# A change to a kernel

A Trainium2 kernel in raw Bass. Each change is traced through the code before it is run; then its result is given, and at the end why.

## The inputs

From the reference program:

~~~python
D_MODEL = 2048
BATCH = 1
SEQ = 256
DEPTH = 1
HEAD_DIM = 64
N_MIX_HEADS = D_MODEL // HEAD_DIM
A_HEADS = 3 * N_MIX_HEADS // 8
B_GROUPS = N_MIX_HEADS // 4
C_HEADS = N_MIX_HEADS - A_HEADS - B_GROUPS
A_WIDTH = A_HEADS * HEAD_DIM
B_WIDTH = B_GROUPS * HEAD_DIM
C_WIDTH = C_HEADS * HEAD_DIM
D_MIX = A_WIDTH + B_WIDTH + C_WIDTH
DILATED_PATTERNS = ((128, 1), (512, 4), (2048, 16))
BLOCK = 128
REL_BUCKETS = 32
REL_MAX_DISTANCE = 2048
CHUNK = 128
W_LORA = 64
A_LORA = 64
G_LORA = 256
C_LORA = W_LORA + A_LORA + G_LORA
C_IN_COLS = 3 * C_WIDTH + C_LORA
RWKV_GN_EPS = 64e-5
MEM_TOKENS = 256
MEM_HEADS = 4
MEM_HEAD_DIM = 128
MEM_INNER = MEM_HEADS * MEM_HEAD_DIM
D_FF = 5632
CONV_WIDTH = 3
IN_COLS = 3 * A_WIDTH + 2 * B_WIDTH + C_IN_COLS
NORM_EPS = 1e-6
NEG_INF = -1e30
DEPTH_2 = 2
HEAD_DIM_2 = 128
WINDOW = 128
RMS_EPS = 1e-6
NEG_INF_2 = -1e30
SWA_HEADS = 8
SWA_KV_HEADS = 2
SWA_WIDTH = SWA_HEADS * HEAD_DIM_2
SWA_KV_WIDTH = SWA_KV_HEADS * HEAD_DIM_2
def setup_inputs(seed=0):
    out = dict(first_inputs(seed))
    for name, value in second_inputs(seed + 1).items():
        if name != "x":
            out[name + "_2"] = value
    return out
def setup_inputs(seed=0):
    import zlib
    import numpy as np
    out = dict(_drawn_inputs(seed))
    spreads = {}
    factors = {'rwkv_a0': 3.366,
     'rwkv_k_k': 8.0,
     'rwkv_ln_bias': 8.0,
     'ffn_conv_b': 7.701,
     'norm_g_2': 8.0,
     'swa_sink_2': 8.0,
     'mla_q_norm_2': 8.0,
     'mla_w_uq_2': 3.237,
     'mla_kv_norm_2': 8.0,
     'diff_lambda_2': 2.766,
     'diff_subln_2': 8.0,
     'final_norm_2': 2.865}
    for name, (base, spread) in spreads.items():
        noise = np.random.default_rng([zlib.crc32(name.encode()), seed]).standard_normal(out[name].shape)
        drawn = base * np.exp(spread * noise) if base else spread * noise
        out[name] = jnp.asarray(drawn.astype(out[name].dtype))
    for name, factor in factors.items():
        out[name] = (out[name] * factor).astype(out[name].dtype)
    return out
~~~

## The kernel

This version passes the check below. Parts that the changes do not touch are left out, as marked.

~~~python
from contextlib import ExitStack
import math
import numpy as np
import concourse.bass as bass
from concourse import mybir
F32 = mybir.dt.float32
F32R = mybir.dt.float32r
I32 = mybir.dt.int32
ALU = mybir.AluOpType
ACT = mybir.ActivationFunctionType
AX = mybir.AxisListType
P = 128
S = 256
TB = S // P
D = 2048
KB = D // P
HD = 64
A_H, B_G, C_H = 12, 8, 12
A_W, B_W, C_W = A_H * HD, B_G * HD, C_H * HD
# ... lines 20 to 28 left out
LAYERS = 2
# ... lines 30 to 53 left out
        self.pe1, self.act1, self.dve1, self.pool1 = chain.n
    def __getitem__(self, name):
        return self.value[name]
class Stage:
# ... lines 58 to 60 left out
        self.n_cols, self.units, self.kb, self.n = n_cols, units, kb, kb * n_cols
# ... lines 62 to 68 left out
    def unit(self, g):
        return self.U + self.units * g
    def parity(self, g):
# ... lines 72 to 88 left out
def lanes_of(n_lanes, lengths):
    left, jobs, nxt = [0] * n_lanes, [[] for _ in range(n_lanes)], 0
# ... lines 91 to 99 left out
def hybrid_two_blocks(nc, I, out):
    with ExitStack() as ctx:
# ... lines 102 to 107 left out
        h_hi, h_lo = h_both[:, 0], h_both[:, 1]
# ... lines 109 to 111 left out
        w_hi = sb("w_hi", [P, 2, 2048], F32R)
        w_lo = sb("w_lo", [P, 2, 2048], F32R)
# ... lines 114 to 116 left out
        arena = sb("arena", [P, ARENA])
# ... lines 118 to 125 left out
        PS = ctx.enter_context(nc.psum_tensor("PS", [P, 8, 512], F32))
# ... lines 127 to 134 left out
        def sp_(at, *dims):
            return view(spare, at, dims)
        def rw(at, *dims):
            return view(raw_flat, at, dims)
        def ar(at, *dims):
            return view(arena, at, dims)
        def sd(at, *dims):
            return view(side, at, dims)
# ... lines 143 to 153 left out
        CAT = 12032
# ... lines 155 to 179 left out
        hi_made, lo_made, unit_used, act_evac, dve_evac, squared, gained = (
# ... lines 181 to 214 left out
        ST2 = []
        for layer in range(LAYERS):
# ... lines 217 to 225 left out
        class Group:
            def __init__(self, st, c, i=None):
                self.st, self.c, self.i = st, c, i
                self.parity = st.parity(c)
                if st.wide is not None:
                    self.bank = st.wide_bank(c)
                self.first = st.unit(c)
                self.g = self.plus(2, c)
            def plus(self, by, k):
                return k if self.i is None else self.i * by + k
            def unit(self, k):
                return self.plus(2 * self.st.units, self.first + k)
            def slot_filled(self, j):
                return self.plus(8 * self.st.units, 16 * ((self.first + j) // 4 + 1))
            def number(self, k):
                return self.plus(2, self.st.G + self.c + k)
        def end_of(st):
            return Group(st, st.groups - 1)
        def load_units(sp, q, first=0, end=None):
            st = q.st
            for j in range(first, end or st.units):
                slot = (q.first + j) % 4
# ... lines 248 to 254 left out
                sp.dma_start(dst, src).then_inc(landed[slot], 16)
# ... lines 256 to 258 left out
        def split_hi(act, q, j):
            st, slot = q.st, (q.first + j) % 4
            if st is ST_UP:
                act.wait_ge(right_landed[slot], q.plus(32, 16 * (q.c + 1)))
            act.wait_ge(landed[slot], q.slot_filled(j))
            if q.first + j >= 2:
                act.wait_ge(unit_used, q.unit(j - 1))
            act.activation(w_hi[:, slot % 2, :st.n], raw[:, slot, :st.n], ACT.Copy).then_inc(hi_made, 1)
        def split_lo(dve, q, j):
            st, slot = q.st, (q.first + j) % 4
            dve.wait_ge(hi_made, q.unit(j + 1))
            dve.tensor_tensor(w_lo[:, slot % 2, :st.n], raw[:, slot, :st.n], w_hi[:, slot % 2, :st.n].bitcast(F32),
                              ALU.subtract).then_inc(lo_made, 1)
        def evac_scalar(act, q):
            act.wait_ge(unit_used, q.unit(q.st.units))
            q.st.scalar_evac(act, q)
        def evac_vector(dve, q):
            dve.wait_ge(unit_used, q.unit(q.st.units))
            q.st.vector_evac(dve, q)
        def group_scalar(act, q, before=None, made=0):
# ... lines 279 to 289 left out
        def group_vector(dve, q, before=None, made=0, between=iter(())):
# ... lines 291 to 321 left out
        def products_scalar(act, st, before=None, made=0, more=False, opening=None, ahead=None, ends=True):
# ... lines 323 to 329 left out
        def products_vector(dve, st, before=None, made=0, more=False, opening=None, ahead=None, scale=iter(())):
# ... lines 331 to 341 left out
        def three_pass(pe, ps, l_hi, l_lo, r_hi, r_lo, start, stop, skip=False):
            pe.matmul(ps, l_hi, r_hi, start=start, stop=False, skip_group_check=skip)
            pe.matmul(ps, l_hi, r_lo, start=False, stop=False, skip_group_check=skip)
            return pe.matmul(ps, l_lo, r_hi, start=False, stop=stop, skip_group_check=skip)
        def multiply(pe, q, j, row=None, ready=None):
            st, bank, slot = q.st, (2 * q.parity, 2 * q.parity + 1), (q.first + j) % 2
            if j == 0 and st.G + q.c >= 2:
                late = 0 if st.wide == 0 and q.c == 0 and q.i is None else -1
                pe.wait_ge(act_evac, q.number(late))
                pe.wait_ge(dve_evac, q.number(late))
            pe.wait_ge(lo_made, q.unit(j + 1))
            if ready:
                ready()
            wh = w_hi[:, slot, :st.n].rearrange("p (k n) -> p k n", k=st.kb)
            wl = w_lo[:, slot, :st.n].rearrange("p (k n) -> p k n", k=st.kb)
            end = st.units * st.kb - 1
            last = None
            if st.tok:
                c0, n = st.tok
                at_once = bool(st.ch)
                for t in range(TB):
                    for k in range(st.kb):
                        kk = j * st.kb + k
                        o = PS[:, bank[1], t * n:(t + 1) * n] if at_once else PS[:, bank[t], :n]
                        hi, lo = st.left(kk) if st.left else (h_hi[:, kk, :], h_lo[:, kk, :])
# ... lines 367 to 371 left out
            if st.wide is not None:
                c0, n = st.ch
                for c in range(n // P):
# ... lines 375 to 380 left out
                    for k in range(st.kb):
                        kk = j * st.kb + k
                        pe.matmul(sums, wh[:, k, cs], h_both[:, :, kk, :], start=kk == 0, stop=False, skip_group_check=True)
                    for k in range(st.kb):
                        kk = j * st.kb + k
                        last = pe.matmul(sums[:, 0, :], wl[:, k, cs], h_hi[:, kk, :], start=False, stop=kk == end,
                                         skip_group_check=True)
            elif st.ch:
                c0, n = st.ch
                for c in range(n // P):
                    for k in range(st.kb):
                        kk = j * st.kb + k
                        o = PS[:, bank[c // 2], (c % 2) * S:(c % 2 + 1) * S]
                        cs = slice(c0 + c * P, c0 + (c + 1) * P)
# ... lines 395 to 400 stand in the diff
            for g in range(1 if opening else 0, st.groups):
                for j in range(st.units):
                    multiply(pe, Group(st, g), j, row if g == 1 and j == 0 else None)
                    yield
        def size(ap):
            return int(np.prod(ap.shape[1:]))
        def plain_evac(st, dst_a, dst_b):
            def scalar(act, q):
                d = dst_a(q.g)
                act.activation(d, PS[:, 2 * q.parity, :size(d)], ACT.Copy).then_inc(act_evac, 1)
            def vector(dve, q):
                d = dst_b(q.g)
                dve.tensor_copy(d, PS[:, 2 * q.parity + 1, :size(d)]).then_inc(dve_evac, 1)
            st.scalar_evac, st.vector_evac = scalar, vector
        def scaled_evac(st, dst_a, dst_b, scale):
            def scalar(act, q):
                d = dst_a(q.g)
                act.wait_ge(scale.pool, scale["rstd"])
                act.activation(d, PS[:, 2 * q.parity, :size(d)], ACT.Copy, scale=scale.rstd[:, 0:1]).then_inc(act_evac, 1)
            def vector(dve, q):
                d = dst_b(q.g)
                dve.wait_ge(scale.pool, scale["rstd"])
                dve.tensor_scalar(d, PS[:, 2 * q.parity + 1, :size(d)], scale.rstd[:, 1:2], None, ALU.mult)\
                   .then_inc(dve_evac, 1)
            st.scalar_evac, st.vector_evac = scalar, vector
        def scaled_to_channels(st, at, blk0, scale):
            def half(g, b):
                return blocks_in(arena[:, bass.ds(g * 1024 + (at + blk0 * S + 512 * b), 512)], 2)
            def scalar(act, q):
                act.activation(half(q.g, 0), blocks_in(PS[:, 2 * q.parity, :], 2), ACT.Copy).then_inc(act_evac, 1)
            def vector(dve, q):
# ... lines 432 to 434 left out
                dve.wait_ge(act_evac, q.number(1))
                dve.tensor_tensor(half(q.g, 0), half(q.g, 0), row, ALU.mult).then_inc(dve_evac, 1)
# ... lines 437 to 447 left out
        def scaled_wide_evac(st, dst, scale):
# ... lines 449 to 451 left out
            def scalar(act, q):
                act.activation(blocks_in(dst(q.g), n), wide_sums(q, 0, 0, n), ACT.Copy).then_inc(act_evac, 1)
            def vector(dve, q):
                d = blocks_in(dst(q.g), n)
                dve.wait_ge(act_evac, q.number(1))
# ... lines 457 to 459 left out
                dve.tensor_tensor(d, d, scale.row.unsqueeze(1).to_broadcast([P, n, S]), ALU.mult).then_inc(dve_evac, 1)
            st.scalar_evac, st.vector_evac = scalar, vector
        def wide_evac(st, dst):
            n = st.ch[1] // P
            def scalar(act, q):
                act.activation(blocks_in(dst(q.g), n), wide_sums(q, 0, 0, n), ACT.Copy).then_inc(act_evac, 1)
            def vector(dve, q):
                d = blocks_in(dst(q.g), n)
                dve.wait_ge(act_evac, q.number(1))
                dve.tensor_tensor(d, d, wide_sums(q, 1, 0, n), ALU.add).then_inc(dve_evac, 1)
# ... lines 470 to 476 left out
        def bc_scalar(act, q):
            act.activation(ar(Z_C, 512), PS[:, 2 * q.parity, :], ACT.Copy).then_inc(act_evac, 1)
        def bc_vector(dve, q):
            dve.tensor_copy(z_b[:, :, 768:1024], PS[:, 2 * q.parity + 1, :].rearrange("p (t n) -> p t n", t=TB))\
               .then_inc(dve_evac, 1)
# ... lines 482 to 484 left out
        def vb_scalar(act, q):
            bank = PS[:, 2 * q.parity, :]
            act.activation(z_v[:, 0, 512:768], bank[:, 0:256], ACT.Copy)
            act.activation(z_b[:, 0, 0:256], bank[:, 256:512], ACT.Copy).then_inc(act_evac, 1)
        def vb_vector(dve, q):
            bank = PS[:, 2 * q.parity + 1, :]
            dve.tensor_copy(z_v[:, 1, 512:768], bank[:, 0:256])
            dve.tensor_copy(z_b[:, 1, 0:256], bank[:, 256:512]).then_inc(dve_evac, 1)
# ... lines 493 to 497 left out
        def sandwich(st, ssq4, sums0):
# ... lines 499 to 502 left out
            def scalar(act, q):
                bank = PS[:, 2 * q.parity, :]
                act.activation(chunk(squares, 0, q.g), bank, ACT.Square, accum_out=ssq4[:, 0, bass.ds(q.g, 1)])
                act.activation(chunk(cat, 0, q.g), bank, ACT.Copy).then_inc(act_evac, 1)
            def vector(dve, q):
                bank = PS[:, 2 * q.parity + 1, :]
                dve.tensor_tensor(chunk(y, 1, q.g), bank, ga(q.g), ALU.mult)
                dve.tensor_copy(chunk(cat, 1, q.g), bank).then_inc(dve_evac, 1)
            def scalar_end(act, q):
                act.wait_ge(dve_evac, q.number(1))
                act.activation(chunk(squares, 1, q.g), chunk(cat, 1, q.g), ACT.Square,
                               accum_out=ssq4[:, 1, bass.ds(q.g, 1)]).then_inc(squared, 1)
            def vector_end(dve, q):
                dve.wait_ge(act_evac, q.number(1))
                dve.tensor_tensor(chunk(y, 0, q.g), chunk(cat, 0, q.g), ga(q.g), ALU.mult).then_inc(gained, 1)
            def scalar_last(act, q):
                act.wait_ge(first_rows, st.early)
                scalar(act, q)
                act.wait_ge(unit_used, q.unit(q.st.units))
# ... lines 522 to 525 left out
            def vector_rest(dve):
                q = end_of(st)
                dve.tensor_tensor(chunk(y, 1, q.g), PS[:, 2 * q.parity + 1, :], ga(q.g), ALU.mult).then_inc(dve_evac, 1)
                dve.wait_ge(dve_evac, q.number(1))
            st.scalar_evac, st.vector_evac, st.scalar_end, st.vector_end = scalar, vector, scalar_end, vector_end
            st.scalar_last, st.vector_last, st.vector_rest = scalar_last, vector_last, vector_rest
        def sandwich_in_place(st, ssq4, sums0):
# ... lines 533 to 536 left out
            def scalar(act, q):
                bank = PS[:, 2 * q.parity, :]
                act.activation(chunk(0, q.g), bank, ACT.Copy)
                act.activation(ar(FF_JUNK, 512), bank, ACT.Square, accum_out=ssq4[:, 0, bass.ds(q.g, 1)])\
                   .then_inc(act_evac, 1)
# ... lines 542 to 638 left out
        def quarters_ready(add):
            def ready(pe, k):
                if k % 4 == 0:
                    pe.wait_ge(add.dve, add[f"x{k // 4}"])
# ... lines 643 to 717 left out
        def turn_pair_tensor(pe, j, n, block, ready=None):
# ... lines 719 to 723 left out
            for k in (2 * n, 2 * n + 1):
                for t in range(TB):
                    at = ((k % 2) * 2 + t) * P
# ... lines 727 to 749 left out
        def opening_tensor(pe, st, j, block, ready=None):
# ... lines 751 to 759 left out
        def opening_scalar(act, st, j, gain=None, rows=iter(()), made=1):
# ... lines 761 to 772 left out
        def opening_vector(dve, st, j, gain=None, rows=iter(()), made=1):
# ... lines 774 to 785 left out
        def unscaled_opening_scalar(act, st, j, gain, squares=iter(()), made=1):
# ... lines 787 to 803 left out
        def unscaled_opening_vector(dve, st, j, gain, quarters=iter(()), made=1):
# ... lines 805 to 819 left out
        def rows_ready(nj):
            def ready(pe, k):
                if k in (0, 4, 8):
                    pe.wait_ge(nj.act, nj[f"a{k // 4}"])
                    pe.wait_ge(nj.dve, nj[f"b{k // 4}"])
# ... lines 825 to 829 left out
        def add_vector(dve, j, ssq, y=y):
# ... lines 831 to 844 left out
        def prepare_tensor(pe):
# ... lines 846 to 849 left out
            for n in range(CB // 2):
# ... lines 851 to 854 left out
                for k in range(2):
                    for t_ in range(TB):
                        at = (t_ * 2 + k) * P
# ... lines 858 to 875 left out
        def prepare_vector(dve):
            for n, k0 in enumerate(SHIFTS):
                diff, z = ar(CAT + (A_W + B_W) * (n % 2), 3, S), zc[:, k0:k0 + 3, :]
# ... lines 879 to 1037 left out
        def lane_of(name, banks, mem, mats, rr, sa, s1, solve, le):
            at_, first = mem
            return dict(name=name, chain=Chain(new, name), banks=banks, mats=mats, kk=at_(first, S), a=at_(first + S, S),
                        bt=at_(first + 2 * S, S), R=rr[0](rr[1], 2, P), SA=sa[0](sa[1], 2, P), S1=s1[0](s1[1], P),
                        X=solve[0](solve[1], 4, P), XT=solve[0](solve[1] + 512, 4, P),
                        U=solve[0](solve[1] + 1024, 4, P), L=le[0](le[1], S), E=le[0](le[1] + S, S),
# ... lines 1044 to 1072 left out
        def own(bank, c=0):
# ... lines 1074 to 1076 left out
        def block_views(j):
            lane, b = j.lane, j.b
            U = lane["U"]
            return (lane, *lane["banks"], zc[:, b, :], zc[:, CB + b, :], U[:, 0:2, :].rearrange("p i t -> p (i t)"),
                    U[:, 2:4, :].rearrange("p i t -> p (i t)"), slice(b * P, (b + 1) * P))
        def recur_tensor(pe, j):
            lane, A, B, r, k, u0, u1, bs = block_views(j)
            mats, X, XT, U, a, kk, bt = (lane[n] for n in ("mats", "X", "XT", "U", "a", "kk", "bt"))
# ... lines 1085 to 1189 left out
        def recur_scalar(act, j):
            lane, A, B, r, k, u0, u1, bs = block_views(j)
            XT, a, kk, bt, L, E = (lane[n] for n in ("XT", "a", "kk", "bt", "L", "E"))
# ... lines 1193 to 1248 left out
        def recur_vector(dve, j):
            lane, A, B, r, k, u0, u1, bs = block_views(j)
            mats, X, XT, U, a, kk, L, E = (lane[n] for n in ("mats", "X", "XT", "U", "a", "kk", "L", "E"))
# ... lines 1252 to 1351 left out
        def finish_tensor(pe, j, made, bank, at=0):
# ... lines 1353 to 1374 left out
        def finish_vector(dve, j, made, bank, mean, var, sq, vb_, at0=0, gates_made=None):
# ... lines 1376 to 1440 left out
        a_norm.kind, a_norm.lane, a_norm.ssq, a_norm.rstd = "norm", head_lanes[1], col(2), col(2)
# ... lines 1442 to 1519 left out
        def put_aside(dve, j):
# ... lines 1521 to 1524 left out
            for t_ in range(TB):
                at = t_ * P + (h % 2) * HD
# ... lines 1527 to 1532 left out
        def attention_norm_scalar(act, j):
# ... lines 1534 to 1536 left out
            act.activation(attention_junk(0), cat[:, 0, 0:A_W], ACT.Square, accum_out=j.ssq[:, 0:1]).then_inc(j.act, 1)
# ... lines 1538 to 1572 left out
        def rounds(n):
            for _ in range(n):
                yield
# ... lines 1576 to 1591 left out
                yield from finish_tensor(pe, j, j.made, j.lane["bank"])
# ... lines 1593 to 1621 left out
        ZT, ZTOK = 0, 4608
# ... lines 1623 to 1625 left out
        W_UQ, W_UKV, DIST, DISTM = 16128, 18432, 20480, 20992
        SINK, LAM, SUBLN, TRIG, INV, POS = 21504, 21512, 21768, 21896, 22024, 22056
        AV, AG, CQ, CKV, KR, BG, CV, CG = 0, 256, 1280, 1664, 1920, 1984, 2496, 3008
        def heads(lanes, n, name, pairs, scale, v, put, put_steps, bias=None, sink=None, put_act=""):
            jobs = []
# ... lines 1631 to 1639 left out
        LANE_BANKS = (2, 3, 0, 1, 4, 5, 6, 7)
        lanes = [dict(chain=Chain(new, f"lane{n}", ("pe", "act", "dve")), bank=LANE_BANKS[n], s=sp_(1024 * n, 512), p=sp_(1024 * n + 512, 512), nm=col(2),
# ... lines 1642 to 1645 left out
        local_lanes = [dict(chain=Chain(new, f"local{n}", ("pe", "act", "dve")), bank=4 + n, s=local_room(n)[0], p=local_room(n)[1], nm=col(2),
                            den=col(2), ex=col(2)) for n in range(4)]
        def on_lanes(jobs, picks, waits, lanes=lanes):
            per_lane = []
            for lane, picked in zip(lanes, picks):
                made = []
                for n, i in enumerate(picked):
                    job = jobs[i]
                    j = Steps(lane["chain"], pe=job["pe"], act=job["act"], dve=job["dve"])
                    j.job, j.lane, j.starts = job, lane, waits if n == 0 else None
                    job["steps"] = j
                    made.append(j)
                per_lane.append(made)
            return per_lane
        def head_tensor(pe, j):
            job, bank, s_, p_ = j.job, j.lane["bank"], j.lane["s"], j.lane["p"]
            if j.starts:
                j.starts(pe)
            else:
# ... lines 1665 to 1672 stand in the diff
                                     stop=m == len(job["pairs"]) - 1)
            last.then_inc(j.pe, 1)
            yield
            yield
            pe.wait_ge(j.act, j["exp1"])
            for kb in range(TB):
                for t_ in range(TB):
                    last = pe.transpose(PS[:, bank, (kb * TB + t_) * P:(kb * TB + t_ + 1) * P],
                                        p_[:, t_ * S + kb * P:t_ * S + (kb + 1) * P], ident[:, :])
# ... lines 1682 to 1685 left out
            for t_ in range(TB):
                for kb in range(TB):
                    last = pe.matmul(PS[:, bank, t_ * P:(t_ + 1) * P], s_[:, (kb * TB + t_) * P:(kb * TB + t_ + 1) * P],
                                     job["v"][:, kb, :], start=kb == 0, stop=kb == TB - 1)
# ... lines 1690 to 1842 left out
        def mem_starts(pe):
            pe.wait_ge(act_evac, ST_MEM_Q.G1)
            pe.wait_ge(dve_evac, ST_MEM_Q.G1)
# ... lines 1846 to 1853 left out
        def up_scalar(act, q):
            if q.c >= 2:
                act.wait_ge(gated_made, q.plus(2, q.c - 1))
            act.activation(rows_up[:, q.parity, :, :], wide_sums(q, 0), ACT.Copy).then_inc(act_evac, 1)
        up_scale = []
        def up_vector(dve, q):
            scale, = up_scale
            dve.wait_ge(act_evac, q.number(1))
# ... lines 1862 to 1865 left out
            dve.tensor_tensor(up, up, scale.row.unsqueeze(1).to_broadcast([P, 4, S]), ALU.mult).then_inc(dve_evac, 1)
        def conv_scalar(act, q):
            act.wait_ge(dve_evac, q.number(1))
# ... lines 1869 to 1885 left out
        def gate_scalar(act, q):
            act.wait_ge(taps, q.plus(4, 2 * q.c + 2))
            act.activation(conv[:, q.parity, 0:2, :], conv[:, q.parity, 0:2, :], ACT.Gelu_apprx_tanh).then_inc(gelu_made, 1)
        def gate_vector(dve, q):
            dve.wait_ge(gelu_made, q.plus(2, q.c + 1))
            dve.tensor_tensor(act_ff[:, bass.ds(q.g * (2 * S), 2 * S)],
                              conv[:, q.parity, 0:2, :].rearrange("p c n -> p (c n)"),
                              conv[:, q.parity, 2:4, :].rearrange("p c n -> p (c n)"), ALU.mult).then_inc(gated_made, 1)
# ... lines 1894 to 1945 left out
        def down_first_scalar(act):
            before = end_of(ST_UP)
            for j in range(ST_DOWN.units):
                act.wait_ge(gated_made, 2 * j + 2)
                if j == FF_EARLY // 4:
                    act.wait_ge(unit_used, ST_UP.U1)
                act.activation(down_hi(j), gated_blocks(j), ACT.Copy).then_inc(ff_hi, 1)
                split_hi(act, Group(ST_DOWN, 0), j)
# ... lines 1954 to 1960 left out
        def down_first_vector(dve):
            before = end_of(ST_UP)
            for j in range(ST_DOWN.units):
# ... lines 1964 to 1966 left out
                split_lo(dve, Group(ST_DOWN, 0), j)
                if j == 1:
                    evac_vector(dve, before)
                elif j == 2:
                    conv_vector(dve, before)
                elif j == 3:
                    gate_vector(dve, before)
                yield
        w_uq, w_ukv = ar(W_UQ, 3, 768), ar(W_UKV, 2, 1024)
# ... lines 1976 to 1982 stand in the diff
        y2 = ar(0, D)
        diff_out = ar(DIFF, TB, 512)
        places = Steps(Chain(new, "places"), pool="d0 d1", act="abs sin",
                       dve="dist far dist_far pos a0 a1 cos k0 k1 k2 r0 r1 over add0 under add1 clip")
        pos_f = col(TB)
        d_i = arena[:, DISTM:DISTM + TB * S].bitcast(I32)
        k_i = arena[:, POS:POS + 128].bitcast(I32)
        k_f = arena[:, POS + 128:POS + 256]
        turns = ar(TRIG, 128)
        def places_vector(dve):
# ... lines 1993 to 2011 left out
            dve.tensor_scalar(k_f, turns, 1 / (2 * math.pi), None, ALU.mult).then_inc(places.dve, 1)
# ... lines 2013 to 2025 left out
            dve.tensor_scalar(k_f, turns, math.pi, -2 * math.pi, ALU.is_gt, ALU.mult).then_inc(places.dve, 1)
            dve.wait_ge(places.dve, places["over"])
            dve.tensor_tensor(turns, turns, k_f, ALU.add).then_inc(places.dve, 1)
            dve.wait_ge(places.dve, places["add0"])
            dve.tensor_scalar(k_f, turns, -math.pi, 2 * math.pi, ALU.is_lt, ALU.mult).then_inc(places.dve, 1)
            dve.wait_ge(places.dve, places["under"])
            dve.tensor_tensor(turns, turns, k_f, ALU.add).then_inc(places.dve, 1)
            dve.wait_ge(places.dve, places["add1"])
            dve.tensor_scalar(turns, turns, 3.1415925, -3.1415925, ALU.min, ALU.max).then_inc(places.dve, 1)
            yield
            yield
        def places_scalar(act):
# ... lines 2038 to 2046 left out
            act.activation(turns, turns, ACT.Sin).then_inc(places.act, 1)
# ... lines 2048 to 2053 left out
        def kv_evac(st, scale):
            def scalar(act, q):
# ... lines 2056 to 2059 left out
                last.then_inc(act_evac, 1)
            def vector(dve, q):
                dve.wait_ge(scale.dve, scale["row"])
                dve.tensor_tensor(ar(ZT + 8 * S, 2, S), blocks_in(PS[:, 2 * q.parity, :], 2),
                                  scale.row.unsqueeze(1).to_broadcast([P, 2, S]), ALU.mult).then_inc(dve_evac, 1)
            st.scalar_evac, st.vector_evac = scalar, vector
        def out2_scalar(act, q):
            act.activation(y2[:, bass.ds(q.g * 512, 512)], PS[:, 2 * q.parity, :], ACT.Copy).then_inc(act_evac, 1)
        def out2_vector(dve, q):
            xs = x[:, 1, bass.ds(q.g * 512, 512)]
            dve.tensor_tensor(xs, xs, PS[:, 2 * q.parity + 1, :], ALU.add).then_inc(dve_evac, 1)
        def out2_vector_end(dve, q):
            dve.wait_ge(act_evac, q.number(1))
# ... lines 2073 to 2077 left out
        def out2_vector_last(dve, q):
            out2_vector_end(dve, q)
            dve.wait_ge(unit_used, q.unit(q.st.units))
# ... lines 2081 to 2084 left out
        def squares_of(layer):
            def scalar_end(act, q):
# ... lines 2087 to 2089 left out
                for t in (0, 1) if q.c == q.st.groups - 1 else (1, 0):
                    if t:
                        act.wait_ge(dve_evac, q.number(1))
# ... lines 2093 to 2099 left out
        for layer, st in enumerate(ST2):
# ... lines 2101 to 2117 left out
        L2 = []
        for layer in range(LAYERS):
            L2.append(dict(
# ... lines 2121 to 2125 left out
                diff=Steps(diff_chain, act="silu", pool="cg0 cg1 rstd", dve="mean n00 n01 n10 n11"),
# ... lines 2127 to 2204 left out
        def ranks_scalar(act, layer):
# ... lines 2206 to 2208 left out
            for (c0, nb, gname, dst), n in zip(RANKS, "qk"):
                wd = nb * P
                if n == "q":
                    act.wait_ge(act_evac, ST2[layer]["tok_end"].G1)
                    act.wait_ge(places.act, places["sin"])
                    for js in L2[layer]["local"][2:]:
                        act.wait_ge(js[-1].pe, js[-1]["mixed"])
                act.activation(ar(QR, wd), ztok[:, 0, c0:c0 + wd], ACT.Square,
                               accum_out=L2[layer][n + "ss"][:, 0:1]).then_inc(r.act, 1)
# ... lines 2218 to 2230 left out
            for blk in range(3):
# ... lines 2232 to 2234 left out
                act.activation(ar(QRT + blk * S, S), PS[:, turn_bank(b), 0:S], ACT.Copy).then_inc(r.act, 1)
        def ranks_vector(dve, layer):
            r = L2[layer]["ranks"]
            yield
            for (c0, nb, gname, dst), n in zip(RANKS, "qk"):
                wd, ss, rs = nb * P, L2[layer][n + "ss"], L2[layer][n + "rs"]
                if n == "q":
                    dve.wait_ge(dve_evac, ST2[layer]["tok_end"].G1)
                    dve.wait_ge(act_evac, ST2[layer]["tok_end"].G1)
                square_vector(dve, ztok[:, 1, c0:c0 + wd], ar(QR + 512, wd), ss).then_inc(r.dve, 1)
# ... lines 2245 to 2276 left out
        def ranks_gpsimd(pool, layer):
            r = L2[layer]["ranks"]
            for n in "qk":
                pool.wait_ge(r.dve, r[n + "mean"])
                power_minus_half(pool, L2[layer][n + "rs"], 2).then_inc(r.pool, 1)
# ... lines 2282 to 2285 left out
        def put_gated(g0):
            def put(dve, j, t_, ps, rden):
                h = j.job["h"]
                if j.job["name"] == "swa" and t_ == 0:
                    g = L2[j.job["layer"]]["gates"]
# ... lines 2291 to 2294 left out
        def put_diff(dve, j, t_, ps, rden):
            h, second = j.job["h"] // 2, j.job["h"] % 2
            d = diff_out[:, t_, h * P:(h + 1) * P]
# ... lines 2298 to 2301 left out
            first = j.job["mate"]["steps"]
            dve.tensor_tensor(rden, rden, L2[layer]["neg_lam"], ALU.mult).then_inc(j.dve, 1)
            dve.wait_ge(j.dve, j[f"lam{t_}"])
            dve.wait_ge(first.dve, first[f"put{t_}"])
            dve.scalar_tensor_tensor(out=d, in0=ps, scalar=rden, in1=d, op0=ALU.mult, op1=ALU.add).then_inc(j.dve, 1)
        def put_diff_scalar(act, j):
            h, second = j.job["h"] // 2, j.job["h"] % 2
            ssq = L2[j.job["layer"]]["ssq"]
# ... lines 2310 to 2320 stand in the diff
                pe.wait_ge(act_evac, st["c_vg"].G1)
                pe.wait_ge(dve_evac, st["c_vg"].G1)
                pe.wait_ge(small_in, 80 * (layer + 1))
                pe.wait_ge(places.dve, places["dist_far"])
                pe.wait_ge(g.act, g["exp"])
                pe.wait_ge(g.dve, g["subln"])
                pe.wait_ge(r.act, r["rc2"])
            def local_starts(pe):
                st = ST2[layer]
                pe.wait_ge(act_evac, st["kv"].G1)
                pe.wait_ge(dve_evac, st["kv"].G1)
# ... lines 2332 to 2334 left out
            swa = heads(lanes, 8, "swa", lambda h: [(zt2[:, h, :], zt2[:, 8 + h // 4, :])], SC,
                        lambda h: ztok[:, :, AV + (h // 4) * P:AV + (h // 4 + 1) * P], put_gated(AG), plain_put,
                        bias=lambda h: (dist_far, -slopes(8)[h] / SC), sink=lambda h: ar(SINK, 8)[:, h:h + 1])
            diff = heads(lanes, 8, "diff", lambda j: [(zt2[half_rows(j), 10 + j // 2, :], zt2[half_rows(j), 14 + j // 2, :])],
                         DSC, lambda j: ztok[:, :, CV + (j // 2) * P:CV + (j // 2 + 1) * P], put_diff, diff_put_steps,
                         bias=lambda j: (dist, -slopes(4)[j // 2] / DSC), put_act=" sq0 sq1")
            mla = heads(lanes, 4, "mla",
                        lambda h: [(mq[:, h, :], mk[:, h, :]), (qrt[half_rows(h), h // 2, :], krt[half_rows(h), :])],
                        (P + 64) ** -0.5, lambda h: mv[:, :, h * P:(h + 1) * P], put_gated(BG), plain_put)
            for a, b in zip(diff[0::2], diff[1::2]):
                b["mate"] = a
            latents = dict(kind="latents", name="latents", pe="q0 q1 k0 k1 v0 v1", act="q0c q1c k0c k1c", dve="v0c v1c")
            jobs = [latents] + diff + mla
            for job in swa + jobs:
                job["layer"] = layer
            for job in mla[1:]:
                job["idle"] = LATENT_ROUNDS
# ... lines 2352 to 2360 stand in the diff
            if j.starts:
                j.starts(pe)
            else:
                pe.wait_ge(j.dve, j.dve0)
            freed = None
            for n, n_k, wsrc, src, stride in (("q", 3, w_uq, cq_t, 192), ("k", 2, w_ukv, ckv_t, 256)):
# ... lines 2367 to 2390 left out
        def latents_scalar(act, j):
            for n, dst in (("q", MQ), ("k", MK)):
                for hp in range(2):
# ... lines 2394 to 2396 left out
                    act.activation(sd(dst + hp * 512, 512), PS[:, j.lane["bank"], :], ACT.Copy).then_inc(j.act, 1)
# ... lines 2398 to 2400 left out
            yield
        def latents_vector(dve, j):
            for _ in range(4):
                yield
                yield
            for t_ in range(TB):
# ... lines 2407 to 2413 stand in the diff
            pe.wait_ge(j.act, j["k1c"])
            pe.wait_ge(j.dve, j["v1c"])
        def lane_tensor(pe, j):
            for _ in range(j.job.get("idle", 0)):
                yield
            yield from (latents_tensor if j.job["kind"] == "latents" else head_tensor)(pe, j)
        def lane_scalar(act, j):
            for _ in range(j.job.get("idle", 0)):
                yield
            yield from (latents_scalar if j.job["kind"] == "latents" else head_scalar)(act, j)
        def lane_vector(dve, j):
            for _ in range(j.job.get("idle", 0)):
                yield
            yield from (latents_vector if j.job["kind"] == "latents" else head_vector)(dve, j)
        lanes2 = [second_heads(layer) for layer in range(LAYERS)]
        def lanes_end(made):
            return [m[-1] for m in made if m]
        def mixed_block(t_, k):
# ... lines 2432 to 2442 stand in the diff
                    last = pe.transpose(PS[:, MIXED_BANKS[n], at:at + P], mixed_block(t, k), ident[:, :])
            last.then_inc(j.pe, 1)
        def mixed_hi(act, j, n):
            act.wait_ge(j.pe, j[f"t{n}"])
            act.activation(h_hi[:, 2 * n:2 * n + 2, :].rearrange("p k n -> p (k n)"), PS[:, MIXED_BANKS[n], :], ACT.Copy)\
               .then_inc(j.act, 1)
        def mixed_lo(dve, j, n):
            dve.wait_ge(j.act, j[f"hi{n}"])
# ... lines 2451 to 2547 stand in the diff
        scaled_to_tokens(ST_MEM_V, v_mem, 0, n_mem)
        mem_rows = ar(0, TB, D)
        mem_squared = new("mem_squared")
        n_x, t_x = norm_job(), turn_job()
        t_out = turn_job()
# ... lines 2553 to 2559 left out
        n_l, t_l, t_mixed = [], [], []
        for layer in range(LAYERS):
            n_l.append(scale_job(add_ffn, L2_ROW, L2_TILE) if layer == 0 else rows_norm[layer - 1])
            t_l.append(turn_job())
            t_mixed.append(turn_job(single=False))
            rows_norm.append(scale_job(None, L2_ROW, L2_TILE) if layer < LAYERS - 1 else
                             summed_norm_job(dict(dve="sum mean out00 out01 out10 out11", pool="rstd")))
            evacuations(ST2[layer], n_l[layer])
        final = rows_norm[-1]
        final_gain = ar(W_UQ, D)
# ... lines 2570 to 2580 left out
        def out_opening_tensor(pe):
# ... lines 2582 to 2586 left out
            for u in range(4):
                pe.wait_ge(t_out.dve, t_out[f"lo{4 * u + 3}"])
# ... lines 2589 to 2643 left out
        def lanes_made(e, made):
            for j in lanes_end(made):
                e.wait_ge(j.dve, j.dve1)
        def mixer(e, recur, side, first=iter(())):
# ... lines 2648 to 2651 left out
        def outputs_ready(layer):
            def ready(pe, k):
                if k % 4 == 0:
                    pe.wait_ge(gained, 12 + 4 * (layer - 1) + k // 4 + 1)
# ... lines 2656 to 2700 left out
        def _(pe):
# ... lines 2702 to 2735 left out
            for layer in range(LAYERS):
                st = ST2[layer]
                ready = outputs_ready(layer) if layer else quarters_ready(add_ffn)
# ... lines 2739 to 3078 left out
~~~

## The check

Each version is built for the chip and then run in the instruction-level simulator with its race detector on. The run must end, and the outputs must be finite and agree with the reference within bounds. A version can fail by a data race, a semaphore race, a deadlock, NaN or inf, wrong values, a read of memory that it has not written, or a refusal by the build. The simulator fills memory that was never written with NaN and refuses most reads of bytes that still belong to an earlier tile. The race detector takes semaphore waits and drains, with what follows from them, as order. Queue order serves between TensorE's matmuls and transposes, except in the row-tile case below; on another engine it does not order a compute instruction's write after an earlier compute instruction's read, whatever the distance. It also counts as data races, when nothing orders them, two engines on one PSUM bank and 32-partition quadrant, reads included; two matmuls from different row tiles of one tiling mode into one bank and quadrant; and two Pool instructions in which different Q7 cores both read or both write the same 16 partitions, the cores being counted from each operand's start partition. A wait on an engine's compute instruction covers its earlier compute instructions. Most reads of SBUF or PSUM bytes last written under another tensor's name are refused, padding included.

## Change 1, to the kernel above

~~~diff
--- before.py
+++ after.py
@@ -395,6 +395,22 @@
                         last = three_pass(pe, o, wh[:, k, cs], wl[:, k, cs], h_hi[:, kk, :], h_lo[:, kk, :],
                                           kk == 0 and c % 2 == 0, kk == end, True)
             last.then_inc(unit_used, 1)
+        def multiply_rows(pe, q, j, t, ready=None):
+            st, bank, slot = q.st, 2 * q.parity + t, (q.first + j) % 2
+            if j == 0 and t == 0:
+                pe.wait_ge(act_evac, q.number(-1))
+                pe.wait_ge(dve_evac, q.number(-1))
+            pe.wait_ge(lo_made, q.unit(j + 1))
+            if ready:
+                ready()
+            wh = w_hi[:, slot, :st.n].rearrange("p (k n) -> p k n", k=st.kb)
+            wl = w_lo[:, slot, :st.n].rearrange("p (k n) -> p k n", k=st.kb)
+            for k in range(st.kb):
+                kk = j * st.kb + k
+                last = three_pass(pe, PS[:, bank, :st.n_cols], h_hi[:, kk, t * P:(t + 1) * P], h_lo[:, kk, t * P:(t + 1) * P],
+                                  wh[:, k, :], wl[:, k, :], kk == 0, kk == st.units * st.kb - 1)
+            if t == TB - 1:
+                last.then_inc(unit_used, 1)
         def products_tensor(pe, st, opening=None, row=None):
             if opening:
                 yield from opening
@@ -1665,8 +1681,7 @@
                 pe.wait_ge(j.dve, j.dve0)
             if job["name"] == "mla":
                 wait_latents(pe, job["layer"])
-                turns = t_mixed[job["layer"]]
-                pe.wait_ge(turns.dve, turns["lo3"])
+                diff_made(pe, job["layer"])
             for t_ in range(TB):
                 for m, (q, k) in enumerate(job["pairs"]):
                     last = pe.matmul(PS[:, bank, t_ * S:(t_ + 1) * S], q[:, t_ * P:(t_ + 1) * P], k, start=m == 0,
@@ -1976,7 +1991,7 @@
         uq4, ukv4 = (m.rearrange("p k (h n) -> p k h n", h=4) for m in (w_uq, w_ukv))
         dist, dist_far = ar(DIST, TB * S), ar(DISTM, TB * S)
         pos_i = arena[:, POS:POS + S + TB].bitcast(I32)
-        MQ, MK, MV, DIFF_JUNK = 2048, 3072, 6144, 7168
+        MQ, MK, MV, DIFF_JUNK = 3072, 7168, ZT, ZT + 1024
         CQT, CKVT, QR, ROT, TMP, QRT, KRT = (CAT + n for n in (0, 768, 1280, 1920, 2688, 3008, 3520))
         DIFF = QR
         trig = ar(TRIG, 2, TB, L2_HALF)
@@ -2310,11 +2325,15 @@
             if second:
                 for t_ in range(TB):
                     act.wait_ge(j.dve, j[f"put{t_}"])
-                    act.activation(sd(DIFF_JUNK + P * (4 * t_ + h), P), diff_out[:, t_, h * P:(h + 1) * P], ACT.Square,
+                    act.activation(ar(DIFF_JUNK + P * (4 * t_ + h), P), diff_out[:, t_, h * P:(h + 1) * P], ACT.Square,
                                    accum_out=ssq[:, 4 * t_ + h:4 * t_ + h + 1]).then_inc(j.act, 1)
         def diff_put_steps(h):
             return "lam0 put0 lam1 put1" if h % 2 else "put0 put1"
-        mq, mk, mv, qrt, krt = sd(MQ, 4, S), sd(MK, 4, S), sd(MV, TB, 512), ar(QRT, 2, S), ar(KRT, S)
+        mq, mk, mv, qrt, krt = sd(MQ, 4, S), sd(MK, 4, S), ar(MV, TB, 512), ar(QRT, 2, S), ar(KRT, S)
+        late_lanes = [dict(lanes[n], bank=(0, 1, 4, 5)[n], s=sp_(at, 512), p=sp_(at + 512, 512))
+                      for n, at in enumerate((2048, 3072, 6144, 7168))]
+        late_lanes += [dict(lanes[4 + n], bank=(6, 0, 1, 4)[n], s=ar(W_UQ + 1024 * n, 512), p=ar(W_UQ + 1024 * n + 512, 512))
+                       for n in range(4)]
         def second_heads(layer):
             def starts(pe):
                 st, g, r = ST2[layer], L2[layer]["gates"], L2[layer]["ranks"]
@@ -2352,9 +2371,10 @@
             L2[layer].update(latents=latents, diff_heads=diff,
                              local=on_lanes(swa, [[n, 4 + n] for n in range(4)], local_starts, local_lanes))
             DIFF_, MLA = 1, 9
-            picks = [[DIFF_ + 0, DIFF_ + 4], [DIFF_ + 1, DIFF_ + 5], [0, MLA], [MLA + 1], [DIFF_ + 2, DIFF_ + 6],
-                     [DIFF_ + 3, DIFF_ + 7], [MLA + 2], [MLA + 3]]
-            return on_lanes(jobs, picks, starts)
+            for n in (2, 3):
+                diff[n]["idle"] = 2
+            picks = [[DIFF_ + n, DIFF_ + 4 + n] for n in range(4)] + [[0, MLA], [MLA + 1], [MLA + 2], [MLA + 3]]
+            return on_lanes(jobs, picks, starts, late_lanes)
         LATENT_ROUNDS = 13
         def latents_tensor(pe, j):
             bank = j.lane["bank"]
@@ -2407,7 +2427,7 @@
                 yield
                 yield
                 dve.wait_ge(j.pe, j[f"v{t_}"])
-                dve.tensor_copy(sd(MV + 512 * t_, 512), PS[:, j.lane["bank"], :]).then_inc(j.dve, 1)
+                dve.tensor_copy(ar(MV + 512 * t_, 512), PS[:, j.lane["bank"], :]).then_inc(j.dve, 1)
             yield
         def wait_latents(pe, layer):
             j = L2[layer]["latents"]["steps"]
@@ -2432,11 +2452,10 @@
             return (ztok[:, t_, AG + k * P:AG + (k + 1) * P] if k < 8 else
                     diff_out[:, t_, (k - 8) * P:(k - 7) * P] if k < 12 else
                     ztok[:, t_, BG + (k - 12) * P:BG + (k - 11) * P])
-        MIXED_ROUND, MIXED_SPLIT = 2, 5
-        MIXED_BANKS = (6, 7, 6, 7, 6, 7, 4, 5)
+        MIXED_BANKS = (7, 7, 7, 7, 7, 5, 7, 5)
         def mixed_turn(pe, j, n):
-            if n in (2, 3):
-                pe.wait_ge(j.dve, j[f"lo{n - 2}"])
+            if n:
+                pe.wait_ge(j.dve, j[f"lo{n - 1 if n < 5 else n - 2 if n > 5 else 3}"])
             for k in (2 * n, 2 * n + 1):
                 for t in range(TB):
                     at = ((k % 2) * 2 + t) * P
@@ -2451,97 +2470,96 @@
             dve.tensor_tensor(h_lo[:, 2 * n:2 * n + 2, :].rearrange("p k n -> p (k n)"), PS[:, MIXED_BANKS[n], :],
                               h_hi[:, 2 * n:2 * n + 2, :].rearrange("p k n -> p (k n)").bitcast(F32),
                               ALU.subtract).then_inc(j.dve, 1)
+        def diff_made(e, layer):
+            for js in lanes2[layer][0:4]:
+                e.wait_ge(js[-1].dve, js[-1].dve1)
         def local_made(e, layer):
             for js in L2[layer]["local"]:
                 e.wait_ge(js[-1].dve, js[-1].dve1)
-        def free_lanes_made(e, layer):
-            for n in (0, 1, 4, 5):
-                j = lanes2[layer][n][-1]
-                e.wait_ge(j.dve, j.dve1)
         def mixed_tensor(pe, layer, j):
-            yield from rounds(MIXED_ROUND)
+            q = Group(ST2[layer]["out"], 0)
+            yield
             local_made(pe, layer)
-            for n in (0, 1):
+            for n in range(4):
                 mixed_turn(pe, j, n)
-            yield
-            yield
-            for n in (2, 3):
+                yield
+                if n == 2:
+                    multiply_rows(pe, q, 0, 0, ready=lambda: pe.wait_ge(j.dve, j["lo1"]))
+                if n == 3:
+                    multiply_rows(pe, q, 0, 1)
+                yield
+            yield from rounds(5)
+            d = L2[layer]["diff"]
+            for t in range(TB):
+                multiply_rows(pe, q, 1, t, ready=lambda: pe.wait_ge(j.dve, j["lo3"]))
+            yield
+            pe.wait_ge(d.dve, d["n11"])
+            for n in (4, 5):
                 mixed_turn(pe, j, n)
             yield
+            multiply_rows(pe, q, 2, 0, ready=lambda: pe.wait_ge(j.dve, j["lo5"]))
+            yield
+            yield
+            multiply_rows(pe, q, 2, 1)
+            yield
         def mixed_scalar(act, layer, j):
-            yield from rounds(MIXED_ROUND + 1)
-            for n in (0, 1):
+            q = Group(ST2[layer]["out"], 0)
+            split_hi(act, q, 0)
+            yield
+            yield
+            for n in range(4):
                 mixed_hi(act, j, n)
-            yield
-            yield
-            for n in (2, 3):
+                yield
+                yield
+            yield from rounds(3)
+            diff_made(act, layer)
+            split_hi(act, q, 1)
+            yield
+            yield
+            yield
+            for n in (4, 5):
                 mixed_hi(act, j, n)
-            yield from rounds(MIXED_SPLIT + 3)
-            free_lanes_made(act, layer)
-            split_hi(act, Group(ST2[layer]["out"], 0), 0)
+            split_hi(act, q, 2)
             yield
         def mixed_vector(dve, layer, j):
-            yield from rounds(MIXED_ROUND + 1)
-            for n in (0, 1):
+            q, ssq, d = Group(ST2[layer]["out"], 0), L2[layer]["ssq"], L2[layer]["diff"]
+            split_lo(dve, q, 0)
+            yield
+            yield
+            for n in range(4):
                 mixed_lo(dve, j, n)
-            yield
-            yield
-            for n in (2, 3):
-                mixed_lo(dve, j, n)
-            yield from rounds(MIXED_SPLIT)
-            ssq, d = L2[layer]["ssq"], L2[layer]["diff"]
+                yield
+                yield
+            yield from rounds(3)
             for job in L2[layer]["diff_heads"]:
                 dve.wait_ge(job["steps"].act, job["steps"].act1)
             dve.tensor_scalar(ssq, ssq, 1.0 / P, EPS, ALU.mult, ALU.add).then_inc(d.dve, 1)
-            yield
-            yield
+            split_lo(dve, q, 1)
             yield
             run(diff_rows(dve, layer))
-            split_lo(dve, Group(ST2[layer]["out"], 0), 0)
+            yield
+            yield
+            for n in (4, 5):
+                mixed_lo(dve, j, n)
+            split_lo(dve, q, 2)
             yield
         def mixed_opening_tensor(pe, layer, j):
-            st, d = ST2[layer]["out"], L2[layer]["diff"]
-            multiply(pe, Group(st, 0), 0, ready=lambda: pe.wait_ge(j.dve, j["lo1"]))
-            yield
             lanes_made(pe, lanes2[layer])
-            pe.wait_ge(d.dve, d["n11"])
-            for n in (4, 5):
-                mixed_turn(pe, j, n)
-            multiply(pe, Group(st, 0), 1, ready=lambda: pe.wait_ge(j.dve, j["lo3"]))
-            yield
             for n in (6, 7):
                 mixed_turn(pe, j, n)
-            multiply(pe, Group(st, 0), 2, ready=lambda: pe.wait_ge(j.dve, j["lo5"]))
-            yield
-            multiply(pe, Group(st, 0), 3, ready=lambda: pe.wait_ge(j.dve, j["lo7"]))
+            multiply(pe, Group(ST2[layer]["out"], 0), 3, ready=lambda: pe.wait_ge(j.dve, j["lo7"]))
             yield
         def mixed_opening_scalar(act, layer, j):
-            q = Group(ST2[layer]["out"], 0)
             lanes_made(act, lanes2[layer])
-            split_hi(act, q, 1)
-            yield
-            for n in (4, 5):
-                mixed_hi(act, j, n)
-            yield
-            split_hi(act, q, 2)
             for n in (6, 7):
                 mixed_hi(act, j, n)
-            yield
-            split_hi(act, q, 3)
+            split_hi(act, Group(ST2[layer]["out"], 0), 3)
             yield
         def mixed_opening_vector(dve, layer, j):
-            q = Group(ST2[layer]["out"], 0)
             lanes_made(dve, lanes2[layer])
-            split_lo(dve, q, 1)
-            yield
-            for n in (4, 5):
-                mixed_lo(dve, j, n)
-            yield
-            split_lo(dve, q, 2)
             for n in (6, 7):
                 mixed_lo(dve, j, n)
-            yield
-            split_lo(dve, q, 3)
+            split_lo(dve, Group(ST2[layer]["out"], 0), 3)
             yield
         n_mem, t_mem = scale_job(None, MEM_ROW, MEM_TILE, "sq1 mean", Chain(new, "mem_norm")), turn_job()
         scaled_to_channels(ST_MEM_K, K_MEM, 0, n_mem)
~~~

### Trace

1. The hunks, in order.
   - New `multiply_rows`: one token half per call, bank `2*q.parity + t`, `unit_used` on the second half.
   - `head_tensor`, mla: the wait on `lo3` becomes `diff_made`.
   - `MQ, MK, MV, DIFF_JUNK = 3072, 7168, ZT, ZT + 1024`: the last two move from `side` to `arena`.
   - `late_lanes`: banks 0,1,4,5 then 6,0,1,4. Scratch is spare 2048, 3072, 6144, 7168, then arena from `W_UQ`.
   - `second_heads`: new picks, and `idle` 2 on `diff[2]` and `diff[3]`.
   - `latents_vector` writes MV in arena.
   - `MIXED_BANKS` becomes 7,7,7,7,7,5,7,5, and `mixed_turn` waits for every n > 0.
   - The mixed and opening generators are re-timed. Units 1 and 2 of "out" move ahead of `lanes_made`, and `free_lanes_made` goes.

2. `multiply_rows`. Where could "out" group 0 write while lanes run? The old opening multiplied unit 0 before `lanes_made`, with lanes 2, 3, 6 and 7 (banks 0, 1, 6, 7) still active and lanes 0 and 1 (banks 2, 3) finished. In a passing version that means parity 1, so banks 2 and 3. No new lane or mixed bank is 2 or 3. Evacuation waits sit at `j == 0 and t == 0`, and the t=1 call follows on the same queue. Each half has its own bank, `start` at kk=0. Unit 3 goes through ordinary `multiply`, which closes the sum. `unit_used` rises once per unit.

3. Shared banks. Lane 5 takes lane 0's bank 0, lane 6 takes bank 1, lane 7 takes bank 4. Can an mla score land while diff still reads? Lanes 4 to 7 carry `[[0, MLA], [MLA + 1], [MLA + 2], [MLA + 3]]`, and every mla head first runs `diff_made(pe, ...)`, which awaits the final `dve1` of lanes 0 to 3. That closes it. Latents use bank 6, which no diff lane owns.

4. Local heads use banks 4 to 7. Lanes 2 and 3 (banks 4, 5) idle two rounds, so their first PE instruction is in round 2. `mixed_tensor` calls `local_made` in round 1. Bank 7 is first used after that call too. Latents first write bank 6 in round 1, still ahead of `local_made` because the lanes are generated first, behind `starts`, whose last wait is `rc2`. `ranks_scalar` awaits `mixed` of local lanes 2 and 3 before its q part, but that alone does not show that DVE has read bank 6. `ranks_tensor` and the line that defines `turn_bank` are left out, so this stays unshown either way. The old version wrote banks 4 and 5 in round 0 behind the same `starts`.

5. Mixed banks. n=0..4 all use bank 7: n waits `lo{n-1}`, and lo follows hi. n=5 uses bank 5 (lane 3) and waits `lo3`, with `n11` awaited just before it. DVE issues n11 after awaiting every diff head's `act1` and after its own puts, so lane 3 is finished. n=6 waits `lo4` (bank 7), n=7 waits `lo5` (bank 5). No access is left open.

6. h rows. The old numbers fit `side` being the 8192 words of `h_both`: MQ at 2048 is hi blocks of n=4,5; MV at 6144 is lo of n=4,5. Now MQ at 3072 is hi of n=6,7 and MK at 7168 is lo of n=6,7. Blocks 4 and 5 are written before `lanes_made`, 6 and 7 after it. The move matches that order.

7. MV in arena 0..1024 overlaps local swa queries, `zt2[:, 0..3]`; DIFF_JUNK 1024..2048 overlaps `zt2[:, 4..7]`. Is PE still reading? DVE writes MV after `v0`, a PE increment from a late round, behind `local_made` in PE order; PE matmuls complete in program order by the Trainium skill's TensorE page. ACT writes junk only after a second diff put, likewise behind local PE work. Later `y2 = ar(0, D)` is written after `unit_used` for all four units, hence after `lanes_made`. Writers precede the readers of MV through `wait_latents` (`v1c`).

8. Weight buffers. The old `free_lanes_made` named lanes 0,1,4,5 (spare 0..2048 and 4096..6144) before unit 0, which fits spare being w_hi then w_lo with slot 0 there. New diff lanes use 2048..4096 and 6144..8192, slot 1. Unit 0 fills slot 0 in round 0, behind `unit_used`; unit 1 fills slot 1 after `diff_made(act)`, and w_lo follows through `hi_made`. Unit 2 needs `unit_used` of unit 0. The removed wait has no remaining object.

9. Scratch in `W_UQ`: 16128 + 4*1024 = 20224, below DIST at 20480. Lane 4's mla head overwrites w_uq only after `wait_latents`, and so do lanes 5 to 7. For the next layer's small loads and for `final_gain = ar(W_UQ, D)`, the lines that issue those DMAs and their waits are left out; if they wait only for latents, they would meet mla scratch. Nothing printed shows that.

10. Deadlock by rounds. PE turns in rounds 1,3,5,7; ACT hi and DVE lo in 2,4,6,8. Turn 1 (round 3) needs lo0 (round 2). Unit 0 multiplies in rounds 6 and 8 with lo1 from round 4. ACT and DVE reach `diff_made` and the `act1` waits in round 13. The old DVE wait on the same `act1` came in round 10 without idling; two idle rounds push the last diff work to at most 12, so 13 has room. PE unit 1 in round 14 needs the round 13 split. n11 comes from DVE round 14, turns 4 and 5 in PE round 15, hi/lo in 16, unit 2 in PE round 16 at the earliest.

11. Could mla heads on PE in round 13 block diff work? Lanes 0 to 3 are generated first, and their PE parts end by round 12, so `diff_made` waits for issued work only. ACT's squares need puts that precede DVE's own `act1` wait. No cycle appears.

12. Operands: arena MV as right operand with spare scratch matches diff's `ztok` operand; arena scratch stays within partitions and banks. Lane columns and chains remain distinct.

13. Weighing: no printed line fails. The riskiest new access is mla scratch over w_uq; within a layer `wait_latents` closes it, while the later DMA's wait is unprinted. Latents in bank 6 are second. A data race there is the alternative; the forecast is a pass.

Verdict before the run: it passes the check (chance of passing: 72 in 100).

### Result

The version passed the check. It also gave the right result on a Trainium2 chip.

## Why change 1 passed

A near version failed with a data race:

~~~text
RaceCondition: Single-core race (core 0)
WRITE(arena) without proper synchronization with prior op READ(arena) which is Activation instruction #908, but this WRITE is only synchronized with Activation instructions through #906.
Prior Instruction I-12983 : ACT Activation wait:S[lane1_dve]>=21 out=[dt.float32@arena_set+768:[[22400, 128], [1, 128]], dt.float32@small_set+239:[[512, 128], [1, 1]]] in=[dt.float32@arena_set+14080:[[22400, 128], [1, 128]], 0, 1, 0] func=ActivationFunctionType.Square  update:S[lane1_act]++1
[cut]
~~~

From that version to this one:

~~~diff
--- before.py
+++ after.py
@@ -1992,7 +1992,7 @@
         dist, dist_far = ar(DIST, TB * S), ar(DISTM, TB * S)
         pos_i = arena[:, POS:POS + S + TB].bitcast(I32)
-        MQ, MK, DIFF_JUNK = 3072, 7168, ZT
+        MQ, MK, MV, DIFF_JUNK = 3072, 7168, ZT, ZT + 1024
         CQT, CKVT, QR, ROT, TMP, QRT, KRT = (CAT + n for n in (0, 768, 1280, 1920, 2688, 3008, 3520))
-        DIFF, MV = QR, ROT
+        DIFF = QR
         trig = ar(TRIG, 2, TB, L2_HALF)
         y2 = ar(0, D)
~~~

The layout could most easily have broken where the latents' value rows sit in `arena`. `DIFF = QR` is 12032 + 1280 = 13312, and `diff_out` fills 13312..14336. The line `MQ, MK, MV, DIFF_JUNK = 3072, 7168, ZT, ZT + 1024` puts `mv` at 0..1024 and the squares' junk at 1024..2048, so neither meets `diff_out` or the other.

The near version had `DIFF, MV = QR, ROT`: MV at 13952..14976, over 13952..14336 of `diff_out`. Its message names a Square that reads 128 words at 14080. That is 13312 + 512 + 2*128, token half 1 of `h` 2, which is `diff[5]`, the second job of lane 1; its output at 768 is `DIFF_JUNK + P * (4 * t_ + h)` with junk at 0. The writer is not named. It is likely the latents' DVE `tensor_copy` for v0, 13952..14464, which waits only for `j.pe`, `v0`, and not for that square.

The new place reuses swa query rows. `local_made(pe, layer)` stands earlier in the PE stream, and the copy waits for a later PE increment.

The deciding rule, from the message and the check: a write must be ordered after an earlier read of the same bytes.

The trace in hindsight. The forecast was right. Step 7 decided it: it put MV at 0..1024 and junk at 1024..2048 and closed the reuse of the query rows by PE order behind `local_made`. It did not set these against `diff_out` at 13312..14336, the overlap that broke the near version. One detail is false: step 12 pairs MV with spare scratch, but the mla heads that read MV run in lanes 4 to 7, whose scratch is in `arena` from `W_UQ`; the verdict did not turn on it.

Step 4 (bank 6), step 6 (`side` as `h_both`), step 8 (the layout of spare) and step 9 (the later DMAs) rested on left-out lines; step 11's "end by round 12" was an estimate. The pass settles the doubts of steps 4 and 9 for the simulator, and a right result was also seen on the chip. Steps 9 and 13 name only w_uq, but the scratch 16128..20224 also crosses `W_UKV` at 18432; `wait_latents` covers both.

To carry over. When a change moves a buffer into a shared arena, compute its byte range against every buffer still read or written at that time, by the writing engine itself too, and name the wait or drain that orders its first write after those accesses.
